# A change to a kernel

A Trainium2 kernel in raw Bass. Each change is traced through the code before it is run; then its result is given, and at the end why.

## The inputs

From the reference program:

~~~python
D_MODEL = 1024
BATCH = 1
SEQ = 512
DEPTH = 2
DEC_BATCH = 8
DEC_SEQ = 1
PAST_LEN = 4096
PAGE_SIZE = 128
R_HEADS = 4
R_DK = 128
R_DV = 128
G_HEADS = 4
G_EXP = 128
G_DV = 128
M_INNER = 2 * D_MODEL
M_HEADS = 4
M_DH = M_INNER // M_HEADS
M_CONV = 4
QKV_BLOCK = 4
D_FF = 2816
CHUNK = 64
EPS = 1e-6
ROPE_BASE = 10000.0
N_EVEN = (DEPTH + 1) // 2
N_ODD = DEPTH // 2
EVEN_IN = 2 * R_HEADS * (R_DK + R_DV) + 2 * G_HEADS * (G_EXP + G_DV)
EVEN_OUT = R_HEADS * R_DV + G_HEADS * G_DV
kernel_name = 'hybrid_retention_hgrn2_mlstm_macaron_step'
~~~

The reference program's inputs, by name, type and shape:

~~~text
x_prompt: float32 [1, 512, 1024]
x_sample: float32 [8, 1, 1024]
state_ret: float32 [8, 1, 4, 128, 128]
state_hgrn: float32 [8, 1, 4, 128, 128]
state_mlstm_C: float32 [8, 1, 4, 512, 512]
state_mlstm_n: float32 [8, 1, 4, 512]
state_mlstm_m: float32 [8, 1, 4]
state_mlstm_conv: float32 [8, 1, 3, 2048]
norm_g: float32 [2, 3, 1024]
final_norm_g: float32 [1024]
ffn_w_gate: float32 [2, 2, 1024, 2816]
ffn_w_up: float32 [2, 2, 1024, 2816]
ffn_w_down: float32 [2, 2, 2816, 1024]
ev_w_in: float32 [1, 1024, 4096]
ev_w_out: float32 [1, 1024, 1024]
ret_norm_g: float32 [1, 4, 128]
hg_norm_g: float32 [1, 4, 128]
hg_lb_logits: float32 [3, 512]
ml_w_in: float32 [1, 1024, 4096]
ml_conv_w: float32 [1, 4, 2048]
ml_conv_b: float32 [1, 2048]
ml_w_q: float32 [1, 512, 4, 4]
ml_w_k: float32 [1, 512, 4, 4]
ml_w_v: float32 [1, 512, 4, 4]
ml_w_ig: float32 [1, 6144, 4]
ml_b_ig: float32 [1, 4]
ml_w_fg: float32 [1, 6144, 4]
ml_b_fg: float32 [1, 4]
ml_norm_g: float32 [1, 4, 512]
ml_skip: float32 [1, 2048]
ml_w_down: float32 [1, 2048, 1024]
~~~

## The kernel

This version passes the check below. Parts that the changes do not touch are left out, as marked.

~~~python
import math
from contextlib import ExitStack
import numpy as np
import concourse.bass as bass
from concourse import mybir
F32 = mybir.dt.float32
F32R = mybir.dt.float32r
U32 = mybir.dt.uint32
ALU = mybir.AluOpType
ACT = mybir.ActivationFunctionType
AX = mybir.AxisListType
P = 128
DM = 1024
KD = DM // P
TP = 512
# ... lines 16 to 18 left out
NC = TP // P
# ... lines 20 to 22 left out
NH = 4
MI = 2048
KM = MI // P
# ... lines 26 to 37 left out
C_ID, C_CAUS, C_BD, C_SEL, C_EYE = 0, 128, 256, 288, 800
# ... lines 39 to 66 left out
        ev[:, E_D + h * TP:E_D + (h + 1) * TP] = np.where(tt >= ss, np.exp(lg * np.maximum(tt - ss, 0)), 0.0)
        for c in range(NC):
            ev[:, E_KDEC + c * NH + h] = np.exp(lg * (TP - 1 - c * P - np.arange(P)))
    for n, b in enumerate(LEVELS + [0]):
        if b:
            m = (s // (2 * b) == t // (2 * b)) & (s % (2 * b) < b) & (t % (2 * b) >= b)
        else:
            m = s == t
        ev[:, E_MASK + n * P:E_MASK + (n + 1) * P] = m
    ev[:, E_RESET:E_RESET + TP] = (np.arange(TP) % P != 0)[None]
    return pers, ev
def hybrid_trunk(nc, a, o):
    ctx = ExitStack()
    with ctx:
        sems = {}
        CARRY = {"o_qk": ("g_s", 32), "o_qke": ("g_cp", 32), "o_tok": ("g_le", 28), "o_tke": ("g_ee", 28), "o_e": ("g_lv", 28),
                 "o_s": ("g_x", 8), "o_p": ("g_b", 8), "o_num": ("g_qk", 8), "o_h": ("e_rot", 8), "o_sq": ("g_o", 4),
                 "o_ss": ("g_ss", 4), "o_sd": ("g_sd", 4), "o_v": ("g_nm", 4), "o_y": ("hn_y", 8), "o_yh": ("hn_hi", 8),
                 "o_yl": ("hn_lo", 8), "o_c": ("r_s", 16), "o_n": ("g_z", 4), "o_bd": ("g_tr", 4), "o_dm": ("g_vt", 4),
                 "o_nm": ("g_u", 4), "o_row": ("g_pv", 4), "c_qk": ("r_p", 16), "c_out": ("r_tr", 4), "o_pn": ("r_kd", 4),
                 "o_ds": ("r_vt", 4), "o_den": ("r_pv", 4), "o_gu": ("r_o", 4), "o_ab": ("r_st", 4), "o_vc": ("r_ss", 4),
                 "c_q": ("r_sd", 4), "o_ne": ("es_o", 2), "c_fa": ("es_k", 2), "s_row": ("es_q", 2), "o_sa": ("st_q", 16), "o_ks": ("g_k", 4),
                 "o_dg": ("g_f", 4), "u_dec": ("e_kv", 16), "u_new": ("e_new", 16),
# ... lines 90 to 96 stand in the diff
                sems[name] = ctx.enter_context(nc.semaphore("s_" + name))
            return sems[name]
        def reach(name, n):
            return S(name), n + (CARRY[name][1] if name in CARRY else 0)
        def ld_count(u, j, elsewhere):
            return 8 * (u - elsewhere - j % 2) + 16
        base = (nc.sbuf_base + 63) // 64 * 64
        avail = nc.sbuf_usable_end - base
        cur = [0]
        def place(name, shape, dt=F32, at=None):
            size = (int(np.prod(shape[1:])) * 4 + 31) // 32 * 32
            offset = cur[0] if at is None else at
            if at is None:
                cur[0] += size
            assert offset + size <= avail, (name, offset + size, avail)
            return nc.alloc_sbuf_tensor_at("m_" + name, list(shape), dt, offset=base + offset)
        x = place("x", [P, KD, T])
        pers = place("pers", [P, C_PERS])
        vec1 = place("vec1", [P, V1_ROWS + 1])
        eps_n = vec1[:, V1_ROWS:V1_ROWS + 1]
        vec2 = place("vec2", [P, V2_ROWS])
        ones = place("ones", [P, P])
        lbv = place("lbv", [P, 8, NH])
# ... lines 120 to 208 left out
        cbuf = place("cbuf", [P, KM, NS * 3])
        w4 = place("w4", [P, 3, KM, 4])
        gw = place("gw", [P, 2, KM, NS])
        tail = cur[0]
        c_stage = place("c_stage", [NS * 3, MI], at=tail)
        gwr = place("gwr", [P, 2, 3, KM, 4, 4], at=h_end)
        gwp = place("gwp", [P, KM, 4, 4], at=h_end + 6144)
        assert h_end + 6144 + 1024 <= h_at + 3 * KM * T * 4
        y_hi = place("y_hi", [P, KM, T], F32R, at=h_at)
        y_lo = place("y_lo", [P, KM, T], F32R, at=h_at + KM * T * 4)
        v8 = place("v8", [NS, 2, DH], at=cur[0])
        rows = place("rows", [P, 2, DH])
        n_tok = rows[32:32 + NS * NH, 0, :]
        neg_m = rows[96:96 + NH, 1, :]
        exp_m = rows[64:64 + NH, 1, :]
        h8 = place("h8", [P, DH])
        gc = place("gc", [P, NC, NH])
        wcol = place("wcol", [P, NC, NH])
        nmt = place("nmt", [P, NH])
        m4 = place("m4", [NH, 6, NS])
        b4 = place("b4", [NH, 4])
        ab = place("ab", [P, NH, 3, NS], at=211008)
        wks = place("wks", [P, NH, 4, NS], at=211392)
        nt = place("nt", [P, 4, NS * NH], at=211904)
# ... lines 233 to 238 stand in the diff
        cur[0] = n_at
        mq = place("mq", [P, 4, T])
        mk = place("mk", [P, 4, T])
        k_tok = place("k_tok", [P, NC, DH])
        m_vtok = place("m_vtok", [P, NC, DH])
        assert cur[0] <= n_end
        cur[0] = h_at + 2 * KM * T * 4
        OS = 4
        o_raw = place("o_raw", [P, OS, 4 * P])
        o_hi = place("o_hi", [P, OS, 4 * P], F32R)
        o_lo = place("o_lo", [P, OS, 4 * P], F32R)
        assert cur[0] <= h_at + (2 * KM + 4 * (NH - 1)) * T * 4
        cur[0] = w_at
        CR = 5
        bd = place("bd", [P, 3, 4, P])
        conv_o = place("conv_o", [11, MI], at=cur[0])
        c_ring = place("c_ring", [P, CR, DH])
        md4 = place("md4", [P, NC, P])
        m_p = place("m_p", [P, 1280])
        st_c = place("st_c", [P, 2, DH])
        qcs = place("qcs", [P, 3, DH])
        assert cur[0] <= w_end
        qc = [qcs[:, 0, :], qcs[:, 1, :], qcs[:, 2, :], acc[:, 0:DH]]
# ... lines 262 to 266 left out
        negm_b, m_e = tmp[2][:, 0:TP], tmp[3][:, 0:TP]
# ... lines 268 to 276 left out
        ps = ctx.enter_context(nc.psum_tensor("ps", [P, 8, 512], F32))
# ... lines 278 to 286 left out
        ident = pers[:, C_ID:C_ID + P]
# ... lines 288 to 292 left out
        def shaped(u):
            return S("e_af"), len([w for w in range(u + 1) if EV[w][0] in (4, 5, 7)])
# ... lines 295 to 361 left out
        def _(sp):
# ... lines 363 to 396 left out
            def even_update(u):
                for m in even_blocks(u):
# ... lines 399 to 407 left out
                    sp.dma_start(u_ring[:, 4 + i, :], e_scr[r, b:b + 1, :].to_broadcast([P, NH * P])).then_inc(S(f"u_slot{4 + i}"), 16)
            def update(u):
                for n in blocks_of(u):
                    if n % 4 == 0:
# ... lines 412 to 414 left out
                        sp.dma_start(vb[m % 2], v_scr[m // NS, m % NS:m % NS + 1, :].to_broadcast([P, DH])).then_inc(S(f"ld_vb{m % 2}"), 16)
# ... lines 416 to 530 left out
            for c in range(5):
                rows = P if c < NC else NS
                sp.wait_ge(*reach("y_out", c + 1))
# ... lines 534 to 540 left out
        def _(pool):
            nc.gpsimd.memset(ones[:, :], 1.0).then_inc(S("ones"), 1)
            nc.gpsimd.memset(acc[:, :], 0.0).then_inc(S("x_acc"), 1)
            linked = [0]
            def link(ins):
                linked[0] += 1
                ins.then_inc(S("pool_own"), 1)
                pool.wait_ge(S("pool_own"), linked[0])
# ... lines 549 to 569 left out
            for h in range(NH):
# ... lines 571 to 574 left out
                for n in range(NL):
# ... lines 576 to 578 left out
                    ref = b[:, :, 0, s - 1:s].to_broadcast([P, TP // (2 * s), s])
# ... lines 580 to 615 left out
            pool.wait_ge(S("cbuf"), 1)
# ... lines 617 to 620 left out
            pool.dma_start(n_tok, a["state_mlstm_n"].rearrange("b n h k -> (b n h) k")).then_inc(S("ld_n"), 16)
            pool.dma_start(o["conv_s"][:, 0, 0:2, :], a["state_mlstm_conv"][:, 0, 1:3, :]).then_inc(S("conv_sent"), 16)
            pool.wait_ge(S("w_lo"), first_unit["out_o"])
            def block_diag(h):
                if h:
                    pool.wait_ge(*reach("o_tok", 5 * h))
                for i in range(3):
                    ins = nc.gpsimd.tensor_tensor(bd[:, i, :, :].rearrange("p k (n o) -> p k n o", o=4),
                                                  w4[:, i, 4 * h:4 * h + 4, :].rearrange("p k (a o) -> p k a o", a=1).to_broadcast([P, 4, 32, 4]),
                                                  pers[:, C_BD:C_BD + 32].rearrange("p (a n b) -> p a n b", a=1, b=1).to_broadcast([P, 4, 32, 4]),
# ... lines 631 to 636 left out
            with nc.allow_non_contiguous_dma(reason="a few numbers"):
                pool.wait_ge(S("gt_m"), 1)
                pool.dma_start(o["m_p"].rearrange("b n h -> (n h) b"), b4[:, 2:3]).then_inc(S("sent"), 16)
# ... lines 640 to 650 left out
            for h in range(NH):
# ... lines 652 to 656 left out
                nc.gpsimd.tensor_tensor(md4[:, :, :], negm_b.rearrange("p (c t) -> p c t", c=NC),
                                        pers[:, C_CAUS:C_CAUS + P].rearrange("p (a t) -> p a t", a=1).to_broadcast([P, NC, P]), ALU.add)\
# ... lines 659 to 663 left out
            pool.wait_ge(*reach("n_out", 2))
            pool.dma_start(o["n_p"].rearrange("b n h (k p) -> (b n h k) p", p=P), npt[:, :]).then_inc(S("n_sent"), 16)
            pool.dma_start(o["n_s"].rearrange("b n h k -> (b n h) k"), n_tok).then_inc(S("n_sent"), 16)
# ... lines 667 to 687 left out
        def _(act):
            done = [0]
            def link(ins):
                done[0] += 1
                ins.then_inc(S("act_own"), 1)
                act.wait_ge(S("act_own"), done[0])
# ... lines 694 to 706 left out
            def square(xs, d, dd):
                act.wait_ge(S("x_add"), KD * xs + d + 1)
                act.wait_ge(S("ones"), 1)
# ... lines 710 to 814 left out
            def ffn_s(q):
                for c in range(2):
# ... lines 817 to 839 left out
                    for d in range(KD):
# ... lines 841 to 851 left out
                        if q and d == 5:
                            act.wait_ge(S("cbuf_tr"), 1)
                            nc.scalar.activation(cbuf[:, :, :], ps[:, 5, 0:KM * NS * 3].rearrange("p (k c) -> p k c", k=KM), ACT.Copy)\
                                .then_inc(S("cbuf"), 1)
# ... lines 856 to 919 left out
            act.wait_ge(S("ones"), 1)
            nc.scalar.activation(tmp[0][:, 0:1], ones[:, 0:1], ACT.Copy)
# ... lines 922 to 956 left out
            def shape(u):
                g, h = EV[u]
                if g == 5:
                    act.wait_ge(*evicted(u))
                    nc.scalar.activation(gk[:, h, :], gf[:, h, :], ACT.Sigmoid, scale=-1.0)
                    nc.scalar.activation(gf[:, h, :], gf[:, h, :], ACT.Sigmoid).then_inc(S("e_af"), 1)
                elif g == 4:
                    act.wait_ge(*evicted(u))
                    nc.scalar.activation(gq[:, h, :], gq[:, h, :], ACT.Silu).then_inc(S("e_af"), 1)
                elif g == 7:
                    act.wait_ge(*evicted(u))
                    nc.scalar.activation(gg(h), gg(h), ACT.Sigmoid).then_inc(S("e_af"), 1)
# ... lines 969 to 1012 left out
            for u in range(32):
# ... lines 1014 to 1028 left out
                if u == 29:
                    sample_values(0)
                    act.wait_ge(*evicted(27))
                    for h in range(NH):
                        nc.scalar.activation(rg[:, h, :], rg[:, h, :], ACT.Silu).then_inc(S("r_g"), 1)
# ... lines 1034 to 1101 left out
            u0 = first_unit["in_o"]
            for u in range(32):
                if u < 31 and u != 1:
                    hi(u0 + u + 1, (u + 1) % 4, KD)
                if u == 0:
                    norm_root(4, by_rstd)
                    hi(u0 + 2, 2, KD)
                if 2 <= u <= KM + 1:
                    act.wait_ge(S("o_cv"), u - 1)
                    nc.scalar.activation(xc[:, u - 2, :], tmp[u % 2][:, :], ACT.Silu).then_inc(S("o_xc"), 1)
                if u == 31:
                    act.wait_ge(S("gt_m"), 1)
                    nc.scalar.activation(exp_m, exp_m, ACT.Exp).then_inc(S("gt_e"), 1)
                    nc.scalar.activation(m4[:, 2:5, :], m4[:, 2:5, :], ACT.Exp).then_inc(S("gt_e"), 1)
                if u >= KM:
                    act.wait_ge(S("o_ev"), u + 1)
                    nc.scalar.activation(zz[:, u - KM, :], zz[:, u - KM, :], ACT.Silu).then_inc(S("o_z"), 1)
                if u == KM + 5:
                    act.wait_ge(*reach("gt_f", 1))
                    link(nc.scalar.activation(gx4, lf4, ACT.Abs))
                    link(nc.scalar.activation(gx4, gx4, ACT.Exp, scale=-1.0))
                    nc.scalar.activation(gx4, gx4, ACT.Ln, bias=1.0).then_inc(S("gt_l"), 1)
            act.wait_ge(*reach("gt_c", 1))
# ... lines 1125 to 1130 stand in the diff
            for i in range(4):
                act.wait_ge(*reach("conv_tr", i + 1))
                nc.scalar.activation(conv_o[:, i * 512:(i + 1) * 512], ps[0:11, 4 + i, :], ACT.Copy).then_inc(S("conv_o"), 1)
            def y_high(k):
                act.wait_ge(*reach("o_y", k + 1))
                nc.scalar.activation(y_hi[:, k, 0:TP], tmp[k % 2][:, 0:TP], ACT.Copy).then_inc(S("o_yh"), 1)
            def square_h(h, j):
                act.wait_ge(*reach("o_h", 4 * h + j + 1))
                if j >= 2:
                    act.wait_ge(*reach("o_sa", 3 * h + j - 1))
                nc.scalar.activation(tmp[min(j, 1)][:, 0:TP], xm[:, 4 * h + j, 0:TP], ACT.Square).then_inc(S("o_sq"), 1)
            def root(h):
                act.wait_ge(*reach("o_v", h + 1))
                nc.scalar.activation(rstd[:, 0:TP], rstd[:, 0:TP], ACT.Sqrt).then_inc(S("o_sd"), 1)
            def sample_rows(h):
                act.wait_ge(*reach("c_q", 2 * (h + 1)))
                nc.scalar.activation(h8[:, :], ps[:, 7, :], ACT.Copy, accum_out=s8[:, 3:4]).then_inc(S("o_h8e"), 1)
            def sample_square(h):
                act.wait_ge(S("s_cen"), h + 1)
                nc.scalar.activation(ps[:, 6, :], h8[:, :], ACT.Square, accum_out=s8[:, 4:5]).then_inc(S("s_sq"), 1)
            def sample_root(h):
                act.wait_ge(S("s_var"), h + 1)
                nc.scalar.activation(s8[:, 4:5], s8[:, 4:5], ACT.Sqrt).then_inc(S("s_sd"), 1)
# ... lines 1154 to 1178 left out
            for h in range(NH):
# ... lines 1180 to 1208 left out
                for c in range(NC):
# ... lines 1210 to 1212 left out
                        if h:
                            act.wait_ge(*reach("o_h", 4 * h))
                    else:
                        act.wait_ge(*reach("o_p", NC * h + c))
                    last = nc.scalar.activation(m_e[:, 0:P], md4[:, c, :], ACT.Exp, bias=gc[:, c, h:h + 1])
                    if n > P:
                        last = nc.scalar.activation(m_e[:, P:n], negm_b[:, (c + 1) * P:TP], ACT.Exp, bias=gc[:, c, h:h + 1])
                    last.then_inc(S("o_e"), 1)
                    if h and c == 0:
                        y_high(4 * p)
                        y_high(4 * p + 1)
                    elif h and c < 3:
                        y_high(4 * p + c + 1)
                if h:
                    sample_rows(p)
                    sample_square(p)
                first_product(h, 0)
                new_state(h, 0)
                first_product(h, 1)
                if h:
                    sample_root(p)
                new_state(h, 1)
                first_product(h, 2)
# ... lines 1236 to 1245 stand in the diff
                    for i in range(OS):
                        o_high(i)
                square_h(h, 0)
                square_h(h, 1)
                act.wait_ge(*reach("o_n", h + 1))
                nc.scalar.activation(npo[:, 4 * h:4 * h + 4], ps[:, 6, 0:4], ACT.Copy).then_inc(S("o_ne"), 1)
            wd = a["ml_w_down"][0].rearrange("(k p) n -> p k n", p=P)
            def out_load(i):
                d, q = OUT_O[i]
                act.wait_ge(S("w_lo"), first_unit["out_o"] + i - OS + 1)
                act.dma_start(o_raw[:, i % OS, :].rearrange("p (k c) -> p k c", k=4), wd[:, 4 * q:4 * q + 4, d * P:(d + 1) * P])\
                    .then_inc(S(f"ld_o{i % OS}"), 16)
            p = NH - 1
            out_load(4)
            out_load(5)
            square_h(p, 2)
            square_h(p, 3)
            first_product(p, 6)
            out_load(6)
            out_load(7)
            o_high(4)
            o_high(5)
            first_product(p, 7)
# ... lines 1269 to 1282 left out
            act.wait_ge(*reach("n_tr", 1))
            nc.scalar.activation(npt[:, :], ps[0:NH * 4, 6, 0:P], ACT.Copy).then_inc(S("n_out"), 1)
            nc.scalar.activation(n_tok, ps[0:NS * NH, 7, :], ACT.Copy).then_inc(S("n_out"), 1)
# ... lines 1286 to 1304 left out
            for c in range(5):
                act.wait_ge(*reach("y_tr", c + 1))
                rows = P if c < NC else NS
                nc.scalar.activation(y_tok[0:rows, c, 0:512], ps[0:rows, y_bank(c), :], ACT.Copy, scale=y_scale[0:rows, c:c + 1]).then_inc(S("y_out"), 1)
        @block.vector
        def _(dve):
            done = [0]
            v = nc.vector
            def link(ins):
                done[0] += 1
                ins.then_inc(S("dve_own"), 1)
                dve.wait_ge(S("dve_own"), done[0])
# ... lines 1317 to 1328 left out
            def norm(s, row):
                dve.wait_ge(S("std"), s + 1)
                v.reciprocal(row, row).then_inc(S("r_ev"), 1)
# ... lines 1332 to 1635 left out
            def gate_weights(i, g):
# ... lines 1637 to 1639 left out
                link(v.tensor_tensor(gwp[:, :, :, :], w4[:, i, :, :].rearrange("p k (o a) -> p k o a", a=1).to_broadcast([P, KM, 4, 4]),
# ... lines 1641 to 1646 left out
            dve.wait_ge(S("vec_tr"), 1)
# ... lines 1648 to 1686 left out
            link(v.reciprocal(lbv[:, 7, :], lbv[:, 7, :]))
# ... lines 1688 to 1720 left out
            def cumulate(h):
# ... lines 1722 to 1730 left out
                v.tensor_tensor(e_y[:, :].rearrange("p (c t) -> p c t", c=NC), bch[:, :, P - 1:P].to_broadcast([P, NC, P]), bch,
                                ALU.subtract).then_inc(S("g_b"), 1)
            def take(h, n):
# ... lines 1734 to 1738 left out
                v.copy_predicated(e_w(h).rearrange("p (c t) -> p c t", c=NC),
                                  tab[:, E_MASK + n * P:E_MASK + (n + 1) * P].bitcast(U32).rearrange("p (a t) -> p a t", a=1)
                                  .to_broadcast([P, NC, P]),
# ... lines 1742 to 1760 left out
            def hgrn_norm(p):
                dve.wait_ge(S("g_sd"), p + 1)
                link(v.reciprocal(sqb[:, :], sqb[:, :]))
# ... lines 1764 to 1806 left out
            def sample_out(r):
                dve.wait_ge(S("es_sd"), 2 - r)
                link(v.reciprocal(qks[:, r], qks[:, r]))
                link(v.tensor_tensor(os[:, r], os[:, r], qks[:, r], ALU.mult))
                g = vec1[:, V_RET + NH * r:V_RET + NH * (r + 1)].rearrange("p (h a) -> p h a", a=1).to_broadcast([P, NH, NS])
# ... lines 1812 to 1822 left out
            def ret_keys(h):
# ... lines 1824 to 1826 left out
                v.tensor_tensor(r_etok[h % 2], ps[:, 4, :].rearrange("p (c k) -> p c k", c=NC),
                                kdec[:, :, h:h + 1].to_broadcast([P, NC, P]), ALU.mult).then_inc(S("r_kd"), 1)
# ... lines 1829 to 1872 left out
            def ret_norm(h):
                dve.wait_ge(S("r_sd"), h + 1)
                link(v.reciprocal(r_sqb[h % 2][:, :], r_sqb[h % 2][:, :]))
                link(v.scalar_tensor_tensor(rv[:, h, 0:TP], rv[:, h, 0:TP], vec1[:, V_RET + h:V_RET + h + 1], r_sqb[h % 2][:, :], ALU.mult, ALU.mult))
            def gated(t):
                src, gate = ((rv, rg[:, t % NH, :]), (gi, gg(t % NH)))[t // NH]
                src = src[:, t % NH, 0:TP]
                if t // NH == 0:
                    dve.wait_ge(S("r_g"), t + 1)
# ... lines 1882 to 1941 left out
            dve.wait_ge(S("cbuf"), 1)
            def convolve(k):
# ... lines 1944 to 1949 left out
                for j in (2, 1, 0):
                    back = 3 - j
                    v.scalar_tensor_tensor(y[:, TP:T], cbuf[:, k, j:NS * 3:3], w(j), y[:, TP:T], ALU.mult, ALU.add)
# ... lines 1953 to 1957 left out
            for u in range(32):
# ... lines 1959 to 1964 left out
                if u == KM + 2:
                    v.tensor_reduce(gsel, ident.rearrange("p (g r) -> p r g", g=4)[:, 0:2 * NH, :], AX.X, ALU.add)
# ... lines 1967 to 1976 left out
                if u == KM + 8:
# ... lines 1978 to 1981 left out
                    link(v.tensor_tensor_scan(bb, ones[0:NH, 0:1].to_broadcast([NH, TP]), lf4[:, 0:TP], 0.0, ALU.mult, ALU.add))
                    link(v.tensor_tensor(gg4, gg4, bb, ALU.subtract))
                if u == KM + 9:
# ... lines 1985 to 1987 left out
                    v.scalar_tensor_tensor(exp_m, bb, -1.0, mm4, ALU.mult, ALU.subtract)
# ... lines 1989 to 2017 left out
            def sample_columns(h):
                dve.wait_ge(*reach("o_qke", 8 * (h + 1)))
                nh = nt[:, :, :].rearrange("p k (b h) -> p k b h", h=NH)[:, :, :, h]
                w3 = lambda r: ab[:, h, r:r + 1, :].to_broadcast([P, 4, NS])
# ... lines 2022 to 2027 left out
            def sample_divisor(h):
# ... lines 2029 to 2031 left out
                link(v.reciprocal(rd[:, :], rd[:, :]))
                v.tensor_tensor(qkr[:, :], ps[:, 3, NS:2 * NS], rd[:, :], ALU.mult)
                link(v.tensor_tensor(aq[:, :], ab[:, h, 0, :], rd[:, :], ALU.mult))
                link(v.tensor_tensor(mqs[:, h % 2], mq[:, :, TP:T], aq[:, :].rearrange("p (a b) -> p a b", a=1).to_broadcast([P, 4, NS]), ALU.mult))
                if h:
                    dve.wait_ge(*reach("c_q", 2 * h - 1))
                v.tensor_tensor(dg[:, :].rearrange("p (g r) -> p r g", g=4)[:, 0:2, :], ident[0:NS, 0:NS].rearrange("p (i g) -> p i g", i=2),
# ... lines 2039 to 2046 left out
            def sample_scale(h):
                dve.wait_ge(S("s_sd"), h + 1)
                link(v.reciprocal(s8[:, 4:5], s8[:, 4:5]))
                v.tensor_scalar(h8[:, :], h8[:, :], s8[:, 4:5], None, ALU.mult).then_inc(S("s_row"), 1)
            def sample_y(h):
                ks = slice(4 * h, 4 * h + 4)
                by = lambda ap: ap.rearrange("p k (i g) -> p k i g", g=4)
                of = lambda c: vec2[:, c + 4 * h:c + 4 * h + 4].rearrange("p (k a b) -> p k a b", a=1, b=1).to_broadcast([P, 4, 2, 4])
# ... lines 2055 to 2063 left out
            def weigh(h, c):
                n, at = TP - c * P, sum(TP - i * P for i in range(c))
                dve.wait_ge(*reach("o_e", NC * h + c + 1))
                dve.wait_ge(*reach("o_s", NC * h + c + 1))
                v.tensor_tensor(m_p[:, at:at + n], ps[:, 4 + c % 2, 0:n], m_e[:, 0:n], ALU.mult).then_inc(S("o_p"), 1)
            def divide(h, j):
                dve.wait_ge(*reach("o_num", 4 * h + j + 1))
                v.tensor_tensor(xm[:, 4 * h + j, 0:TP], ps[:, j, :], m_e, ALU.mult).then_inc(S("o_h"), 1)
# ... lines 2072 to 2075 left out
            for h in range(NH):
# ... lines 2077 to 2082 left out
                if h:
                    dve.wait_ge(*reach("o_sd", h))
                    link(v.reciprocal(rstd[:, 0:TP], rstd[:, 0:TP]))
# ... lines 2086 to 2093 left out
                if h:
                    y_full(4 * p + 3)
                    y_low(4 * p + 2)
                weigh(h, 2)
                if h:
                    y_low(4 * p + 3)
                weigh(h, 3)
                if h:
                    sample_center(p)
                sample_divisor(h)
                samples(h, 0)
                if h:
                    sample_variance(p)
                samples(h, 1)
                if h:
                    sample_scale(p)
                dve.wait_ge(*reach("o_tke", 5 * h + 4))
                link(v.tensor_scalar(vsum[:, :], vsum[:, :], -1.0 / DH, None, ALU.mult))
                samples(h, 2)
                samples(h, 3)
                dve.wait_ge(*reach("o_c", 4 * (h + 1)))
                for c in range(NC):
                    last = v.tensor_scalar(m_vtok[:, c, :], m_vtok[:, c, :], vsum[:, c:c + 1], None, ALU.add)
# ... lines 2117 to 2128 stand in the diff
                    o_low(0)
                    o_low(1)
                samples(h, 4)
                divide(h, 2)
                divide(h, 3)
                if h == NH - 1:
                    o_low(2)
                    o_low(3)
                samples(h, 5)
            p = NH - 1
            samples(p, 6)
            o_low(4)
            samples(p, 7)
            variance(p)
            o_low(6)
            dve.wait_ge(*reach("o_sd", NH))
            link(v.reciprocal(rstd[:, 0:TP], rstd[:, 0:TP]))
            sample_center(p)
            o_low(7)
            sample_variance(p)
            y_full(KM - 4)
            sample_scale(p)
            o_low(8)
# ... lines 2152 to 2187 left out
            v.reciprocal(y_scale[:, 0:5], y_scale[:, 0:5]).then_inc(S("rec"), 1)
            dve.wait_ge(*reach("rec", 1))
            for c in range(5):
                dve.wait_ge(*reach("y_tr", c + 1))
# ... lines 2192 to 2194 left out
        def _(pe):
            mm = nc.tensor.matmul
            def three(u, j, kt, k0, rhs_hi, rhs_lo, out, start, stop, ready=None, count=None):
                pe.wait_ge(S("w_lo"), u + 1)
                for k in range(kt):
                    if ready is not None:
                        pe.wait_ge(S(ready), count + k0 + k + 1)
                    c = slice(k * P, (k + 1) * P)
                    for n, (w, r) in enumerate(((w_hi, rhs_hi), (w_hi, rhs_lo), (w_lo, rhs_hi))):
                        for t in range(2):
                            last = mm(out[:, t, :], w[:, j % 2, c], r[:, k0 + k, t * HT:(t + 1) * HT],
                                      start=start and k == 0 and n == 0, stop=stop and k == kt - 1 and n == 2)
                last.then_inc(S("w_mm"), 1)
            def norm_sums(s):
                pe.wait_ge(S("x_acc"), (KD + 1) * (s + 1))
                for t in range(2):
                    last = mm(pair(3)[:, t, :], ones[:, :], acc[:, t * HT:(t + 1) * HT], start=True, stop=True)
# ... lines 2212 to 2228 left out
            def down(name, kt, upd, hi, lo, ready, count):
                n = upd * KD // 4
                with nc.tensor.Fori(0, n) as i:
                    for j in range(4):
                        three(first_unit[name] + 4 * i + j, j, kt, (j % upd) * kt, hi, lo, pair(j // upd), j % upd == 0,
                              j % upd == upd - 1, ready if j < upd else None, count)
            pe.wait_ge(S("ones"), 1)
            pe.wait_ge(S("ld_pers"), 16)
            pe.wait_ge(S("ld_vec"), 9 * 16)
            nc.tensor.transpose(ps[:, 0, 0:V1_ROWS], v_stage[0:V1_ROWS, 0, :], ident[0:V1_ROWS, 0:V1_ROWS])
            nc.tensor.transpose(ps[:, 1, 0:V2_ROWS], v_stage[0:V2_ROWS, 1, :], ident[0:V2_ROWS, 0:V2_ROWS]).then_inc(S("vec_tr"), 1)
            pe.wait_ge(S("ld_x"), 5 * 16)
            def x_columns(d):
# ... lines 2242 to 2245 left out
                for c in range(NC):
                    nc.tensor.transpose(x_slot(d)[:, c * P:(c + 1) * P], x_tok[:, c, d * P:(d + 1) * P], ident)
                nc.tensor.transpose(x_slot(d)[:, TP:T], x_tok[0:NS, NC, d * P:(d + 1) * P], ident[0:NS, 0:NS]).then_inc(S("x_tr"), 1)
            def plain(u, k):
                c = slice(k * P, (k + 1) * P)
                high, low = (early_hi, early_lo) if u in (2, 3) else (w_hi, w_lo)
                for n, (w, i) in enumerate(((high, 0), (high, 1), (low, 0))):
                    for t in range(2):
# ... lines 2254 to 2257 left out
                        last = mm(pair(u % 4)[:, t, :], w[:, u % 2, c], r, start=k == 0 and n == 0, stop=k == KD - 1 and n == 2)
# ... lines 2259 to 2281 left out
            def sums(b, bank, w, at, i, start, stop):
                for j in range(NT):
                    c = slice(at + j * P, at + (j + 1) * P)
                    for n, (l, r) in enumerate(((w[0], s_hi), (w[0], s_lo), (w[1], s_hi))):
                        last = mm(sbank(b, bank), l[:, c], r[:, j, i, :], start=start and j == 0 and n == 0, stop=stop and j == NT - 1 and n == 2,
# ... lines 2287 to 2318 left out
            def ffn_s(q):
                for c in range(2):
# ... lines 2321 to 2337 left out
                    for d in range(KD):
# ... lines 2339 to 2342 left out
                        if q and c and d == 4:
                            pe.wait_ge(S("ld_conv"), 16)
                            for k in range(KM):
                                last = nc.tensor.transpose(ps[:, 5, k * NS * 3:(k + 1) * NS * 3], c_stage[:, k * P:(k + 1) * P], ident[0:NS * 3, 0:NS * 3])
                            last.then_inc(S("cbuf_tr"), 1)
# ... lines 2348 to 2375 left out
            def hgrn_columns(h):
# ... lines 2377 to 2379 left out
                for c in range(NC):
                    nc.tensor.transpose(ps[:, 4, c * P:(c + 1) * P], gi[:, h, c * P:(c + 1) * P], ident)
                for c in range(NC):
                    last = nc.tensor.transpose(ps[:, 5, c * P:(c + 1) * P], e_y[:, c * P:(c + 1) * P], ident)
                last.then_inc(S("g_tr"), 1)
            def hgrn_update(h):
# ... lines 2386 to 2390 left out
                for c in range(NC):
                    last = mm(ps[:, 6, c * P:(c + 1) * P], e_tok[:, c, :], v_tok[:, c, :], start=True, stop=True)
                last.then_inc(S("g_u"), 1)
            def level(h, n):
# ... lines 2395 to 2398 left out
                for c in range(NC):
                    cc = slice(c * P, (c + 1) * P)
                    l, r = (lev[n % 2][:, cc],) * 2 if n < NL else (gk[:, h, cc], gq[:, h, cc])
                    last = mm(ps[:, 4 + n % 2, cc], l, r, start=True, stop=True)
                last.then_inc(S("g_s"), 1)
            def hgrn_out(h):
# ... lines 2405 to 2409 left out
                for c in range(NC):
                    cc = slice(c * P, (c + 1) * P)
                    last = mm(ps[:, 7, cc], v_tok[:, c, :], e_w(h)[:, cc], start=True, stop=c == 0)
                    if c:
                        last = mm(ps[:, 7, cc], e_s[:, c - 1, :], e_x[:, cc], start=False, stop=True)
                last.then_inc(S("g_pv"), 1)
            def hgrn(h, k):
# ... lines 2417 to 2421 left out
                if k == 1:
# ... lines 2423 to 2426 left out
                    if h:
                        pe.wait_ge(S("g_o"), h)
                        mm(ps[:, 7, :], ones[:, :], sqb[:, :], start=True, stop=True).then_inc(S("g_ss"), 1)
# ... lines 2430 to 2432 left out
            def sample_values(r):
# ... lines 2434 to 2438 left out
                for h in range(NH):
                    last = nc.tensor.transpose(ps[0:NS, 6, h * P:(h + 1) * P], src[:, h, TP:T], ident)
                last.then_inc(S("es_v"), 1)
            def sample_keys(r):
                pe.wait_ge(S("es_q"), 2 - r)
                mm(ps[:, 0, QK + r * 32:QK + r * 32 + 32], ones[:, :], qks[:, r].rearrange("p h b -> p (h b)"), start=True, stop=True)\
                    .then_inc(S("es_k"), 1)
            def state_q(m):
                r, b = 1 - m // NS, m % NS
                pe.wait_ge(S(f"u_slot{m % 4}"), 16 * (m // 4 + 1))
                for h in range(NH):
                    at32 = QS + r * 32 + h * NS + b
                    last = mm(ps[:, 0, at32:at32 + 1], e_ring[:, m % 4, h, :], qs[:, r, h, b:b + 1], start=True, stop=True)
                last.then_inc(S("st_q"), 1)
            def sample_squares(r):
                pe.wait_ge(S("es_o"), 2 - r)
                mm(ps[:, 0, SS + r * 32:SS + r * 32 + 32], ones[:, :], qs[:, r].rearrange("p h b -> p (h b)"), start=True, stop=True)\
                    .then_inc(S("es_ss"), 1)
            def ret_columns(h):
# ... lines 2458 to 2462 left out
                for c in range(NC):
                    nc.tensor.transpose(ps[:, 4, c * P:(c + 1) * P], rk[:, h, c * P:(c + 1) * P], ident)
                for c in range(NC):
                    last = nc.tensor.transpose(ps[:, 5, c * P:(c + 1) * P], rv[:, h, c * P:(c + 1) * P], ident)
# ... lines 2467 to 2501 left out
            for h in range(NH):
                for c in range(NC):
# ... lines 2504 to 2509 left out
                    mm(out, rk[:, h, c * P:(c + 1) * P], rq[:, h, c * P:TP], start=True, stop=True).then_inc(S("r_s"), 1)
# ... lines 2511 to 2520 left out
                for c in range(NC):
                    pe.wait_ge(S("r_p"), NC * h + c + 1)
                    last = mm(ps[:, 6 + h % 2, c * P:TP], r_vtok[h % 2][:, c, :], e_p[:, at:at + TP - c * P], start=c == 0, stop=c == NC - 1)
# ... lines 2524 to 2530 left out
                for c in range(NC):
                    last = mm(ps[:, 0, 0:P], r_etok[h % 2][:, c, :], r_vtok[h % 2][:, c, :], start=c == 0, stop=c == NC - 1)
                last.then_inc(S("r_st"), 1)
                if h:
                    pe.wait_ge(S("r_o"), h)
                    mm(ps[:, 6 + (h - 1) % 2, :], ones[:, :], r_sqb[(h - 1) % 2][:, :], start=True, stop=True).then_inc(S("r_ss"), 1)
# ... lines 2537 to 2540 left out
            mm(ps[:, 7, :], ones[:, :], r_sqb[1][:, :], start=True, stop=True).then_inc(S("r_ss"), 1)
            def out_e(d, ks, start):
                u = first_unit["out_e"] + d
                pe.wait_ge(S("w_lo"), u + 1)
                for k in ks:
                    pe.wait_ge(S("hn_lo"), (k - NH) % (2 * NH) + 1)
                    c = slice(k * P, (k + 1) * P)
                    for n, (w, r) in enumerate(((w_hi, e_hi(k)), (w_hi, e_lo(k)), (w_lo, e_hi(k)))):
                        for t in range(2):
                            last = mm(pair(OUT_E[d])[:, t, :], w[:, d % 2, c], r[:, t * HT:(t + 1) * HT],
# ... lines 2551 to 2575 left out
                three(first_unit["in_o"] + KM + j, j, KD, 0, n_hi, n_lo, pair(j), True, True)
            pe.wait_ge(S("o_xc"), KM)
            for k in range(0, KM, 4):
                for s, src in enumerate((xc, xm)):
                    for t in range(2):
                        for g in range(4):
                            last = mm(pair(3)[32 * g:32 * g + NS, t, :], gw[:, s, k + g, :], src[:, k + g, t * HT:(t + 1) * HT],
                                      start=k == 0 and s == 0, stop=k == KM - 4 and s == 1)
            last.then_inc(S("gt_mm"), 1)
            pe.wait_ge(*reach("gt_g8", 1))
            for t in range(2):
                for r in range(2):
                    last = mm(pair(3)[32 * r:32 * r + NH, t, :], gsel[:, (1 - r) * NH:(2 - r) * NH], g_parts[:, t * HT:(t + 1) * HT],
                              start=True, stop=True)
            last.then_inc(S("gt_fg"), 1)
            three(first_unit["in_o"] + KM + 2, 2, KD, 0, n_hi, n_lo, pair(2), True, True)
            pe.wait_ge(*reach("gt_f", 1))
            three(first_unit["in_o"] + KM + 3, 3, KD, 0, n_hi, n_lo, pair(3), True, True)
            with nc.tensor.Fori(1, 4) as i:
                for j in range(4):
                    three(first_unit["in_o"] + KM + 4 * i + j, j, KD, 0, n_hi, n_lo, pair(j), True, True)
            pe.wait_ge(S("o_ev"), 30)
            pe.wait_ge(S("gt_m"), 1)
            pe.wait_ge(S("gt_e"), 2)
            pe.wait_ge(S("ld_n"), 16)
            for k in range(4):
# ... lines 2602 to 2607 stand in the diff
                last = mm(ps[:, 3, h * 3 * NS:(h + 1) * 3 * NS], sel(h), m4[:, 2:5, :].rearrange("p r b -> p (r b)"), start=True, stop=True)
            last.then_inc(S("gt_c"), 1)
            for i in range(4):
                pe.wait_ge(S("o_ev"), 31 + i // 2)
                for j in range(4):
                    last = nc.tensor.transpose(ps[0:11, 4 + i, j * P:(j + 1) * P], xm[:, 4 * i + j, TP - 3:T], ident)
                last.then_inc(S("conv_tr"), 1)
            pe.wait_ge(*reach("gt_cc", 1))
            def gather(h, half):
                pe.wait_ge(*reach("c_qk", 3 * (NS * h + 4 * half + 4)))
                for g in range(4):
                    last = mm(ps[32 * g:32 * g + 2, 7, :], pers[:, C_EYE + half * NS:C_EYE + half * NS + 2], qc[g], start=False, stop=half == 1)
                last.then_inc(S("c_q"), 1)
            def gather_new(h):
                pe.wait_ge(*reach("o_dg", h + 1))
                if h:
                    pe.wait_ge(S("o_h8e"), h)
                mm(ps[:, 7, :], dg[:, :], v8[:, h % 2, :], start=True, stop=False)
            def sample_columns(h):
                pe.wait_ge(*reach("s_row", h + 1))
                for j in range(4):
                    last = nc.tensor.transpose(ps[:, 6, j * P:(j + 1) * P], h8[:, j * P:(j + 1) * P], ident)
                last.then_inc(S("s_col"), 1)
            def square_sum(h):
# ... lines 2632 to 2637 stand in the diff
                for t in range(8):
                    j = t // 2
                    if h and t < 2:
                        pe.wait_ge(*reach("o_h", 4 * p + 2 * t + 2))
                    if not h and t == 2:
                        pe.wait_ge(S("conv_o"), 4)
                    if t >= 3:
                        pe.wait_ge(*reach("o_qke", 8 * h + t - 2))
                    for i in range(2):
                        last = mm(pair(t % 3)[:, i, :], bd[:, t % 2, j, :], xc[:, 4 * h + j, i * HT:(i + 1) * HT], start=True, stop=True)
                    last.then_inc(S("o_qk"), 1)
                if h:
                    square_sum(p)
                pe.wait_ge(*reach("o_qke", 8 * (h + 1)))
                for c in range(5):
                    if c >= 2:
                        pe.wait_ge(*reach("o_tke", 5 * h + c - 1))
                    cols = slice(c * P, (c + 1) * P) if c < NC else slice(TP, T)
                    m = P if c < NC else NS
                    for j in range(4):
                        js = slice(j * P, (j + 1) * P)
                        if c < NC:
                            nc.tensor.transpose(ps[:, 2 * (c % 2), js], mk[:, j, cols], ident)
                        last = mm(ps[0:m, 2 * (c % 2) + 1, js], xm[:, 4 * h + j, cols], bd[:, 2, j, :], start=True, stop=True)
# ... lines 2662 to 2664 left out
                    if c == 1:
                        mm(ps[:, 4, :], sel(h, 96), neg_m, start=True, stop=True).then_inc(S("o_row"), 1)
                pe.wait_ge(*reach("o_nm", h + 1))
                def inside(c):
                    if c >= 2:
                        pe.wait_ge(*reach("o_p", NC * h + c - 1))
                    for j in range(4):
                        last = mm(ps[:, 4 + c % 2, 0:TP - c * P], mk[:, j, c * P:(c + 1) * P], mq[:, j, c * P:TP], start=j == 0, stop=j == 3)
                    last.then_inc(S("o_s"), 1)
                inside(0)
                inside(1)
                pe.wait_ge(*reach("o_pn", h + 1))
                pe.wait_ge(*reach("o_tke", 5 * h + 4))
                for k in range(4):
                    last = mm(ps[:, 3, 0:2 * NS], ones[:, :], pnk[:, k, :], start=k == 0, stop=k == 3)
                last.then_inc(S("o_ds"), 1)
                inside(2)
                inside(3)
                def state(k):
                    if k >= 2:
                        pe.wait_ge(*reach("c_out", 4 * h + k - 1))
                    for c in range(NC):
                        last = mm(ps[:, k % 2, :], k_tok[:, c, k * P:(k + 1) * P], m_vtok[:, c, :], start=c == 0, stop=c == NC - 1)
                    last.then_inc(S("o_c"), 1)
                pe.wait_ge(*reach("o_tke", 5 * (h + 1)))
                state(0)
                state(1)
                gather_new(h)
                state(2)
                state(3)
                if h:
                    sample_columns(p)
                pe.wait_ge(*reach("o_p", NC * (h + 1)))
# ... lines 2698 to 2707 stand in the diff
                    if v == 0:
                        pe.wait_ge(*reach("o_vc", h + 1))
                        pe.wait_ge(*reach("c_out", 4 * h + 3))
                    elif v == 1:
                        pe.wait_ge(*reach("c_out", 4 * h + 4))
                    elif v == 3:
                        pe.wait_ge(*reach("o_dg", h + 1))
                    for c in range(NC):
# ... lines 2716 to 2721 stand in the diff
                for k in range(4):
                    last = mm(ps[:, 6, k:k + 1], k_tok[:, 0, k * P:(k + 1) * P], ones[:, 0:1], start=True, stop=True)
                last.then_inc(S("o_n"), 1)
            def out_unit(i):
                d, q = OUT_O[i]
                pe.wait_ge(S("w_lo"), first_unit["out_o"] + i + 1)
                if i == 0:
                    pe.wait_ge(*reach("o_h", 4 * NH - 2))
                if i == 3:
                    pe.wait_ge(*reach("o_h", 4 * NH))
                if i == 9:
                    pe.wait_ge(*reach("n_out", 2))
                if i == 12:
                    pe.wait_ge(*reach("o_yl", KM + NH))
                if d >= 4 and q == 0:
                    pe.wait_ge(S("x_add"), KD * X_STAGE["out_o"] + d - 3)
                for k in range(4):
                    c = slice(k * P, (k + 1) * P)
                    for n, (w, r) in enumerate(((o_hi, y_hi), (o_hi, y_lo), (o_lo, y_hi))):
                        for t in range(2):
                            last = mm(pair(d % 4)[:, t, :], w[:, i % OS, c], r[:, 4 * q + k, t * HT:(t + 1) * HT],
                                      start=q == 0 and k == 0 and n == 0, stop=q == 3 and k == 3 and n == 2)
                last.then_inc(S("w_mm"), 1)
# ... lines 2745 to 2760 left out
            nc.tensor.transpose(ps[0:NH * 4, 6, 0:P], npo[:, :], ident)
            for k in range(4):
                last = nc.tensor.transpose(ps[0:32, 7, k * P:(k + 1) * P], nt[:, k, :], ident)
            last.then_inc(S("n_tr"), 1)
# ... lines 2765 to 2768 left out
            def y_rows(c, ds):
                rows = P if c < NC else NS
                for d in ds:
                    last = nc.tensor.transpose(ps[0:rows, y_bank(c) + d // 4, d % 4 * P:(d % 4 + 1) * P], z[:, d, c * P:c * P + rows], ident)
                if KD - 1 in ds:
                    last.then_inc(S("y_tr"), 1)
# ... lines 2775 to 2778 left out
            for c in range(5):
                rows = P if c < NC else NS
                last = mm(ps[0:rows, 0, c:c + 1], acc[:, c * P:c * P + rows], ones[:, 0:1], start=True, stop=True)
# ... lines 2782 to 2788 left out
            pe.wait_ge(*reach("y_out", 1))
            pe.wait_ge(*reach("y_half", 1))
            y_rows(4, range(KD))
_OUTS = [("y_prompt", (1, TP, DM)), ("y_sample", (NS, 1, DM)), ("ret_p", (1, 1, NH, P, P)), ("hgrn_p", (1, 1, NH, P, P)),
         ("C_p", (1, 1, NH, DH, DH)), ("n_p", (1, 1, NH, DH)), ("m_p", (1, 1, NH)), ("conv_p", (1, 1, 3, MI)),
# ... lines 2794 to 2810 left out
~~~

## The check

Each version is built for the chip and then run in the instruction-level simulator with its race detector on. The run must end, and the outputs must be finite and agree with the reference within bounds. A version can fail by a data race, a semaphore race, a deadlock, NaN or inf, wrong values, a read of memory that it has not written, or a refusal by the build. The simulator fills memory that was never written with NaN and refuses most reads of bytes that still belong to an earlier tile.

## Change 1, to the kernel above

~~~diff
--- before.py
+++ after.py
@@ -90,7 +90,7 @@
                  "y_sent": ("ld_x", 80), "y_half": ("x_tr", 8),
                  "gt_mm": ("vec_tr", 1), "gt_g8": ("lb_exp", 1), "gt_fg": ("e_tr", 2), "gt_f": ("es_v", 2), "gt_l": ("es_ve", 2),
                  "gt_c": ("es_sd", 2), "gt_cc": ("es_ss", 2), "conv_tr": ("es_y", 2), "rec": ("es_hi", 2), "var": ("es_lo", 2),
-                 "n_tr": ("cbuf_tr", 1), "n_out": ("cbuf", 1), "y_tr": ("r_g", 4), "y_out": ("e_af", 12)}
+                 "n_tr": ("cbuf_tr", 1), "n_out": ("cbuf", 1), "y_tr": ("r_g", 4), "y_out": ("e_af", 12), "o_me": ("vec_tr", 2)}
         def S(name):
             name = CARRY[name][0] if name in CARRY else name
             if name not in sems:
@@ -233,6 +233,8 @@
         npo = place("npo", [P, NH * 4])
         vsum = place("vsum", [P, NC])
         s8 = place("s8", [P, 8])
+        gu = place("gu", [P, NC, NH])
+        rc = place("rc", [P, NC])
         dg = place("dg", [NS, P], at=cbuf_at + 2304)
         assert base + cur[0] <= base + 211008
         npt = place("npt", [NH * 4, P], at=cbuf_at + 768)
@@ -1125,6 +1127,7 @@
             nc.scalar.activation(gc[:, :, :], ps[:, 1, 0:NC * NH].rearrange("p (c h) -> p c h", c=NC), ACT.Copy)
             nc.scalar.activation(nmt[:, :], ps[:, 2, 0:NH], ACT.Copy)
             nc.scalar.activation(ab[:, :, :, :], ps[:, 3, 0:NH * 3 * NS].rearrange("p (h r b) -> p h r b", h=NH, r=3), ACT.Copy)
+            nc.scalar.activation(gu[:, :, :], ps[:, 1, NC * NH:2 * NC * NH].rearrange("p (c h) -> p c h", h=NH), ACT.Copy)
             nc.scalar.activation(nt[:, :, :], ps[:, 0, 0:P].rearrange("p (k n) -> p k n", k=4), ACT.Copy).then_inc(S("gt_cc"), 1)
             act.wait_ge(*reach("gt_cc", 1))
             KS = DH ** -0.5
@@ -1236,10 +1239,10 @@
                 new_state(h, 2)
                 first_product(h, 3)
                 new_state(h, 3)
-                act.wait_ge(*reach("o_den", h + 1))
-                nc.scalar.activation(m_e, ps[:, 4, :], ACT.Abs).then_inc(S("o_ab"), 1)
                 if h:
                     sample_high(p)
+                act.wait_ge(*reach("o_gu", h + 1))
+                nc.scalar.activation(m_e, ps[:, 5, :], ACT.Copy).then_inc(S("o_me"), 1)
                 first_product(h, 4)
                 first_product(h, 5)
                 if h == NH - 1:
@@ -2117,12 +2120,13 @@
                 last.then_inc(S("o_vc"), 1)
                 if h:
                     sample_y(p)
-                dve.wait_ge(*reach("o_ab", h + 1))
-                dve.wait_ge(*reach("o_gu", h + 1))
-                link(v.tensor_tensor(m_e, m_e, ps[:, 5, :], ALU.max))
-                link(v.reciprocal(m_e, m_e))
+                dve.wait_ge(*reach("o_den", h + 1))
+                link(v.scalar_tensor_tensor(rc[:, :], ps[:, 4, 0:NC], -1.0, gu[:, :, h], ALU.mult, ALU.max))
+                link(v.tensor_tensor(rc[:, :], ps[:, 4, 0:NC], rc[:, :], ALU.max))
+                v.reciprocal(rc[:, :], rc[:, :]).then_inc(S("o_ab"), 1)
                 if h:
                     sample_low(p)
+                dve.wait_ge(*reach("o_me", h + 1))
                 divide(h, 0)
                 divide(h, 1)
                 if h == NH - 1:
@@ -2602,6 +2606,7 @@
                 nc.tensor.transpose(ps[:, 0, k * 32:(k + 1) * 32], n_tok[:, k * P:(k + 1) * P], ident[32:64, 32:64])
             for c in range(NC):
                 nc.tensor.transpose(ps[:, 1, c * NH:(c + 1) * NH], gi4[:, c * P:(c + 1) * P], ident[0:NH, 0:NH])
+                nc.tensor.transpose(ps[:, 1, (NC + c) * NH:(NC + c + 1) * NH], exp_m[:, c * P:(c + 1) * P], ident[64:64 + NH, 64:64 + NH])
             sel = lambda h, r=0: pers[r:r + NH, C_SEL + h * P:C_SEL + (h + 1) * P]
             for h in range(NH):
                 mm(ps[:, 2, h:h + 1], sel(h, 96), neg_m[:, TP - 1:TP], start=True, stop=True)
@@ -2632,6 +2637,11 @@
                 pe.wait_ge(*reach("o_sa", 3 * (h + 1)))
                 pe.wait_ge(*reach("o_ne", h + 1))
                 mm(ps[:, 6, :], ones[:, :], tmp[0][:, 0:TP], start=True, stop=True).then_inc(S("o_ss"), 1)
+            def spread(col, bank, ready, h, done):
+                pe.wait_ge(*reach(ready, h + 1))
+                for c in range(NC):
+                    last = mm(ps[:, bank, c * P:(c + 1) * P], col[:, c:c + 1].to_broadcast([P, P]), ident, start=True, stop=True)
+                last.then_inc(S(done), 1)
             for h in range(NH):
                 p = h - 1
                 pe.wait_ge(*reach("o_bd", h + 1))
@@ -2698,10 +2708,10 @@
                 for v in range(-1, 4):
                     at = 0
                     if v == -1:
-                        mm(ps[:, 5, :], sel(h, 64), exp_m, start=True, stop=True).then_inc(S("o_gu"), 1)
-                        for c in range(NC):
-                            last = mm(ps[:, 4, c * P:TP], ones[:, :], m_p[:, at:at + TP - c * P], start=c == 0, stop=c == NC - 1)
-                            at += TP - c * P
+                        for t in range(NC):
+                            for c in range(t + 1):
+                                at = sum(TP - i * P for i in range(c)) + (t - c) * P
+                                last = mm(ps[:, 4, t:t + 1], m_p[:, at:at + P], ones[:, 0:1], start=c == 0, stop=c == t)
                         last.then_inc(S("o_den"), 1)
                         gather(h, 0)
                         continue
@@ -2716,6 +2726,8 @@
                         last = mm(ps[:, v, c * P:TP], m_vtok[:, c, v * P:(v + 1) * P], m_p[:, at:at + TP - c * P], start=c == 0, stop=c == NC - 1)
                         at += TP - c * P
                     last.then_inc(S("o_num"), 1)
+                    if v == 0:
+                        spread(rc[:, :], 5, "o_ab", h, "o_gu")
                 pe.wait_ge(*reach("o_ks", h + 1))
                 if h:
                     pe.wait_ge(S("s_y"), h)
~~~

### Trace

1. The diff, hunk by hunk.
   - CARRY: `o_me` on semaphore `vec_tr`, offset 2.
   - SBUF: `gu` [P, NC, NH] (64 bytes), `rc` [P, NC] (16, padded to 32).
   - ACT setup: one more copy, PSUM bank 1 columns 16 to 31 into `gu`.
   - ACT per head: the Abs of bank 4 goes, `sample_high(p)` moves up, and bank 5 is copied to `m_e` after `o_gu`.
   - DVE: max and reciprocal now run on `rc`, which increments `o_ab`; `divide` waits for `o_me`.
   - PE setup: transposes of `exp_m` into bank 1, beside those of `gi4`.
   - PE: `spread` is defined; the denominator becomes four columns of bank 4; `spread` into bank 5 follows v == 0.

2. Semaphore `vec_tr`. One increment comes from the vector transposes and one from `gt_mm` (offset 1), so it stands at 2. `o_me` adds one per head: the wait for h = 0 is 3 and for h = 3 is 6. The `gt_mm` increment precedes `gt_f`, `gt_m` and `gt_c`, so it is spent before any `o_me`. `o_ab` (offset 4 on `r_st`), `o_gu` (4 on `r_o`) and `o_den` keep one increment per head. The engine that increments changes for `o_ab`. The counts agree.

3. Space. Growth is 96 bytes per partition, ahead of `assert base + cur[0] <= base + 211008`. The placements that fix the total are left out, so no sum can be formed.

4. The denominator. `inside(c)` puts keys on partitions and tokens c*P to TP on the free axis. For t, c the offset is `sum(TP - i * P for i in range(c)) + (t - c) * P`.
   - t = 0: c = 0, at = 0.
   - t = 2: c = 0 at 256; c = 1 at 512 + 128 = 640; c = 2 at 896.
   - t = 3: c = 3 at 512 + 384 + 256 = 1152, ending at 1280, the width of `m_p`.

   Each output is m_p-block.T times a ones column, hence the sum over keys for 128 tokens. Could a start in bank 4 wipe another column? The Trainium skill's PSUM page says the first matmul clears bits over the whole bank but not data. Group t closes before t + 1 starts, so finished sums stay.

5. The divisor. DVE forms max(-den, gu), then max(den, that), which equals max(|den|, exp_m). Each instruction has one PSUM input and one SBUF input. Both intermediate steps are linked, and the reciprocal increments `o_ab`. `gu[:, :, h]` is [P, 4], matching bank 4 columns 0 to 3. In `spread`, lhsT[k, m] = rc[k, c] and rhs is the identity, so out[m, n] = rc[n, c], the row wanted on every partition. The values are right.

6. Do the waits form a cycle? For h = 0:
   - PE increments `o_den`, runs `gather(0, 0)`, then v == 0 after `o_vc` and `c_out` 3, then waits for `o_ab`.
   - DVE has already issued `samples(h, 0)` to `samples(h, 3)` and `o_vc`; it waits for `o_den`, then increments `o_ab`.
   - ACT has done `new_state(h, 3)` and waits for `o_gu`.
   - PE spreads, ACT copies, DVE divides.

   For h = 3, `sample_high(p)` comes before the `o_gu` wait and `sample_y(p)` before `o_den`. `sample_low(p)`, between `o_ab` and the `o_me` wait, no longer sits behind an ACT step that needs it. The bodies of the sample helpers are left out; the visible order shows no loop.

7. Banks 4 and 5 and `m_e`. PE waits for `o_p` at NC * (h + 1) before overwriting bank 4, and therefore before bank 5. ACT overwrites `m_e` after `o_gu`, which follows that same wait, so the last `weigh` has read it. The next writer of banks 4 and 5 is the next head's t = 2 unit in pair(2). PE has by then waited for `o_h` at 4p + 4, which follows `o_me`. For the last head, `out_unit(0)` waits for `o_h` 14, after `divide(3, 1)`. `rc` is rewritten only after DVE has passed `o_me`. All of these are ordered.

8. Who writes `gu` before its first read? ACT copies it just before the copy that increments `gt_cc`. PE waits for `gt_cc` before the heads, and DVE reads after `o_den`. `exp_m` itself is covered by `pe.wait_ge(S("gt_e"), 2)`. Bank 1 columns 16 to 31 are filled by the four `exp_m` transposes before `gt_c`. The bytes are written.

9. The neighbours of those transposes. The loop now issues, for c = 0 to 3:
   - `transpose(ps[:, 1, c * NH:...], gi4[...], ident[0:NH, 0:NH])`, operands at partitions 0 to 3;
   - `transpose(ps[:, 1, (NC + c) * NH:...], exp_m[...], ident[64:64 + NH, 64:64 + NH])`, operands at partitions 64 to 67, since `exp_m = rows[64:64 + NH, 1, :]`.

   By the skill's TensorE page the row tile follows the operands' start partition: 0 for the first and 64 for the second, each with K = 4. Both write all 128 partitions of bank 1, four fp32 columns each, back to back and eight times alternating. No wait stands between them.

10. Does queue order close this? The same page says MATMULs start and end in program order, but tiles in distinct row groups run concurrently, their starts about 4 ns apart. The PSUM page says different row tiles cannot access one bank at the same time and that software must synchronise them. Two such writes into one bank and quadrant raise `PSUM_COLLISION` at four or more fp32 columns per matmul. Here the width is exactly four. The columns are disjoint (c = 0: 0 to 3 against 16 to 19), but the conflict goes by bank and quadrant, so that does not help.

11. Did the earlier setup already mix them? In the visible lines, bank 0 takes `n_tok` (rows 32), bank 1 `gi4` (rows 0), bank 2 `sel(h, 96)` (rows 96) and bank 3 `m4` (rows 0). Each bank had a single row group there. The old `exp_m` product, `sel(h, 64)`, had bank 5 to itself. The mixing within bank 1 is new.

12. Weighing. Arithmetic, counts and cross-engine ordering close. The one open place is bank 1 during setup: adjacent transposes from row tiles 0 and 64 write the same bank and quadrants with nothing between them, on every schedule. Whether the simulator's detector treats two TensorE writes this way is not settled by the printed lines, so some chance of a pass remains. The forecast is a PSUM bank conflict, met before the first mLSTM head.

Verdict before the run: it fails with a data race (chance of passing: 45 in 100).

### Result

The version failed with a data race.

~~~text
PsumBankConflict: PSUM bank conflict (core 0): PE WRITE(ps) and the earlier PE WRITE(ps) both use PSUM bank 1, partitions 0-31, and nothing orders them: the earlier instruction is PE instruction #12989 and engine PE is only synchronized with PE instructions through #12936. PSUM collision: two Tensor Engine matmuls from different row tiles (stationary operands at SBUF partitions 0 and 64, tiling mode 32x128) write the same PSUM bank quadrant (partitions 0-127 and 0-127) without ordering. The PE array runs different row tiles of one tiling mode concurrently; on trn2 this is NRT error 1004 (PSUM_COLLISION) at 4 or more fp32 columns per matmul and silently wrong sums at 1-2 columns.
Prior Instruction I-23426 :  PE Matmult out=[dt.float32@ps_set+512:[[4096, 128], [1, 4]]] in=[dt.float32@m_pers_50_set:[[864, 4], [1, 4]], dt.float32@m_tmp1_58_set:[[520, 4], [1, 128]]] start_tensor_calc=True stop_tensor_calc=True is_transpose=True tile_size=(32, 128) tile_position=(0, 0) 
Current Instruction I-23427 :  PE Matmult out=[dt.float32@ps_set+528:[[4096, 128], [1, 4]]] in=[dt.float32@m_pers_50_set+55360:[[864, 4], [1, 4]], dt.float32@m_rows_135_set+66048:[[1024, 4], [1, 128]]] start_tensor_calc=True stop_tensor_calc=True is_transpose=True tile_size=(32, 128) tile_position=(64, 0) 
~~~

## Trying a fix

Steps 9 and 10 found this fault: I-23426 is a `gi4` transpose at tile (0, 0), I-23427 an `exp_m` transpose at tile (64, 0), both in bank 1, partitions 0-127. The repair makes PE wait on `gi4` completion before the first `exp_m` transpose. In this setup banks 0, 2 and 3 each hold one row tile's writes.

~~~diff
--- before.py
+++ after.py
@@ -91,5 +91,6 @@
                  "gt_mm": ("vec_tr", 1), "gt_g8": ("lb_exp", 1), "gt_fg": ("e_tr", 2), "gt_f": ("es_v", 2), "gt_l": ("es_ve", 2),
                  "gt_c": ("es_sd", 2), "gt_cc": ("es_ss", 2), "conv_tr": ("es_y", 2), "rec": ("es_hi", 2), "var": ("es_lo", 2),
-                 "n_tr": ("cbuf_tr", 1), "n_out": ("cbuf", 1), "y_tr": ("r_g", 4), "y_out": ("e_af", 12), "o_me": ("vec_tr", 2)}
+                 "n_tr": ("cbuf_tr", 1), "n_out": ("cbuf", 1), "y_tr": ("r_g", 4), "y_out": ("e_af", 12), "gt_gi": ("vec_tr", 2),
+                 "o_me": ("vec_tr", 3)}
         def S(name):
             name = CARRY[name][0] if name in CARRY else name
@@ -2606,5 +2607,8 @@
                 nc.tensor.transpose(ps[:, 0, k * 32:(k + 1) * 32], n_tok[:, k * P:(k + 1) * P], ident[32:64, 32:64])
             for c in range(NC):
-                nc.tensor.transpose(ps[:, 1, c * NH:(c + 1) * NH], gi4[:, c * P:(c + 1) * P], ident[0:NH, 0:NH])
+                last = nc.tensor.transpose(ps[:, 1, c * NH:(c + 1) * NH], gi4[:, c * P:(c + 1) * P], ident[0:NH, 0:NH])
+            last.then_inc(S("gt_gi"), 1)
+            pe.wait_ge(*reach("gt_gi", 1))
+            for c in range(NC):
                 nc.tensor.transpose(ps[:, 1, (NC + c) * NH:(NC + c + 1) * NH], exp_m[:, c * P:(c + 1) * P], ident[64:64 + NH, 64:64 + NH])
             sel = lambda h, r=0: pers[r:r + NH, C_SEL + h * P:C_SEL + (h + 1) * P]
~~~

All four `gi4` transposes now complete before any `exp_m` transpose starts, so row tiles 0 and 64 never overlap in bank 1. The wait counts 3 on `vec_tr`: one vector transpose, one `gt_mm`, one `gt_gi`; `o_me` therefore starts from 3, and its increments follow through `gt_c`. No semaphore or SBUF is added. The remaining risk is a fault in the head loop, such as a sample helper's left-out wait or the moved `sample_high`, which the early stop may have hidden. Chance of passing: 82 in 100.

The patched version passed the check.

The run confirms the order between the two row tiles in bank 1, the count of 3 on `vec_tr` and the head loop behind it; the patched version was not run on a chip. The patch cures the fault and keeps the whole change, giving up only the overlap of the `exp_m` transposes with the PE work issued before the wait, the `n_tok` transposes into bank 0 included. The forecast's "one vector transpose" is two transposes with one increment, on the second.

## Why change 1 failed

The deciding rule is on the Trainium skill's PSUM page: different row tiles of one tiling mode may not write one bank quadrant at the same time, and software must order them; disjoint columns do not help. Before the change the `gi4` transposes were the only writers of bank 1 in that setup, all from one row tile.

A chip would be harmed: the page reports error 1004 measured at four or more fp32 columns, and each write has four. This kernel on a chip: not run.

The trace in hindsight. The trace's forecast was right. Steps 9 and 10 decided it.

Step 11 is false in "had bank 5 to itself": `inside(1)` and `inside(3)` write `ps[:, 4 + c % 2, ...]`, bank 5, in the same head; the wait on `o_p` came before the old product. In step 5, "Each instruction has one PSUM input and one SBUF input" holds for the two max instructions; the reciprocal reads only `rc`. Step 6 is false in "no longer sits behind an ACT step that needs it": before the change `sample_low(p)` came after the wait for the Abs on `o_ab`, and that Abs waited for `o_den`, not for `sample_low(p)`.

Step 3 rested on left-out placements, step 6 on left-out sample helpers, step 7 on the unprinted `pair`. The first result settles step 12's doubt about the detector, and step 3's space, since the build reached the simulator. The patched version keeps the divisor arithmetic and the `o_gu`, `o_me` handshake, with `o_me` now at offset 3, and its pass bears out both.

To carry over. When a change adds a transpose or matmul whose operands start at another 32-partition row group, list every TensorE writer of the target bank quadrant and look for a wait or an explicit drain between different row tiles of one tiling mode; neither program order nor disjoint columns separates them.
